# A change to a kernel

A Trainium2 kernel in Tile. Each change is traced through the code before it is run; then its result is given, and at the end why.

## The inputs

From the reference program:

~~~python
D_MODEL = 1024
BATCH = 1
SEQ = 256
DEPTH = 1
HEAD_DIM = 64
N_HEADS_MOBA = 8
N_HEADS_SB = 8
W_MOBA = N_HEADS_MOBA * HEAD_DIM
W_SB = N_HEADS_SB * HEAD_DIM
MOBA_BLOCK = 256
MOBA_TOPK = 3
Q_CHUNK = 128
PEER_HEADS = 8
PEER_NKEYS = 128
PEER_N_EXPERTS = PEER_NKEYS * PEER_NKEYS
PEER_QDIM = 256
PEER_HALF = PEER_QDIM // 2
PEER_TOPK = 16
PEER_TOK_CHUNK = 128
RMS_EPS = 1e-6
IN_SPLITS = [W_MOBA, W_MOBA, W_MOBA, W_SB, W_SB, W_SB, D_MODEL, D_MODEL]
IN_WIDTH = sum(IN_SPLITS)
kernel_name = "hybrid_moba_stickbreak_peer_block"
_drawn_inputs = setup_inputs
def setup_inputs(seed: int = 0) -> dict:
    key = jax.random.key(seed)
    ks = jax.random.split(key, 12)
    f32 = jnp.float32
    x = jax.random.normal(ks[0], (BATCH, SEQ, D_MODEL), f32)
    norm1_g = 1.0 + 0.01 * jax.random.normal(ks[1], (DEPTH, D_MODEL), f32)
    w_in = jax.random.normal(ks[2], (DEPTH, D_MODEL, IN_WIDTH), f32) * D_MODEL ** -0.5
    w_out_moba = jax.random.normal(ks[3], (DEPTH, W_MOBA, D_MODEL), f32) * W_MOBA ** -0.5
    w_out_sb = jax.random.normal(ks[4], (DEPTH, W_SB, D_MODEL), f32) * W_SB ** -0.5
    w_mix_out = jax.random.normal(ks[5], (DEPTH, D_MODEL, D_MODEL), f32) * D_MODEL ** -0.5
    norm2_g = 1.0 + 0.01 * jax.random.normal(ks[6], (DEPTH, D_MODEL), f32)
    peer_w_q = jax.random.normal(ks[7], (DEPTH, D_MODEL, PEER_HEADS * PEER_QDIM), f32) * D_MODEL ** -0.5
    peer_sub_keys = jax.random.normal(ks[8], (DEPTH, PEER_HEADS, 2, PEER_NKEYS, PEER_HALF), f32) * PEER_HALF ** -0.5
    peer_u = jax.random.normal(ks[9], (DEPTH, PEER_N_EXPERTS, D_MODEL), f32) * D_MODEL ** -0.5
    peer_v = jax.random.normal(ks[10], (DEPTH, PEER_N_EXPERTS, D_MODEL), f32) * PEER_HEADS ** -0.5
    final_norm_g = 1.0 + 0.01 * jax.random.normal(ks[11], (D_MODEL,), f32)
    return {"x": x, "norm1_g": norm1_g, "w_in": w_in, "w_out_moba": w_out_moba,
            "w_out_sb": w_out_sb, "w_mix_out": w_mix_out, "norm2_g": norm2_g,
            "peer_w_q": peer_w_q, "peer_sub_keys": peer_sub_keys, "peer_u": peer_u,
            "peer_v": peer_v, "final_norm_g": final_norm_g}
def setup_inputs(seed=0):
    import zlib
    import numpy as np
    out = dict(_drawn_inputs(seed))
    spreads = {}
    factors = {'norm1_g': 4.177, 'norm2_g': 17.073, 'final_norm_g': 32.009}
    for name, (base, spread) in spreads.items():
        noise = np.random.default_rng([zlib.crc32(name.encode()), seed]).standard_normal(out[name].shape)
        drawn = base * np.exp(spread * noise) if base else spread * noise
        out[name] = __import__('jax').numpy.asarray(drawn.astype(out[name].dtype))
    for name, factor in factors.items():
        out[name] = (out[name] * factor).astype(out[name].dtype)
    return out
~~~

## The kernel

This version passes the check below.

~~~python
from contextlib import ExitStack
import numpy as np
import concourse.bass as bass
import concourse.tile as tile
from concourse import mybir
from concourse._compat import with_exitstack
F32 = mybir.dt.float32
F32R = mybir.dt.float32r
BF = mybir.dt.bfloat16
U32 = mybir.dt.uint32
AF = mybir.ActivationFunctionType
ALU = mybir.AluOpType
AX = mybir.AxisListType
PSUM = bass.MemoryType.PSUM
D = 1024
T = 256
P = 128
NH = 8
EPS = 1e-6
NEG = -1.0e30
NB = 128
LAST = 3
WARM = 8
TOPK_RATE = 1.1
A_ACT = 2
PT = 128
SYNC = mybir.DependencyInfo(mybir.DependencyClass.Sync, mybir.DependencyReason.DATA)
TC_ARGS = dict(schedule_with_timeline_sim=True)
@with_exitstack
def block_kernel(ctx: ExitStack, tc, x, gt, gf_row, wf, skt, ut, v, consts, out):
    nc = tc.nc
    nc.scalar.preload_act_table_set("natural_log_exp_and_others")
    cp = ctx.enter_context(tc.tile_pool(name="const", bufs=1))
    rawp = ctx.enter_context(tc.tile_pool(name="raw", bufs=4))
    splp = ctx.enter_context(tc.tile_pool(name="split", bufs=2))
    psm = ctx.enter_context(tc.tile_pool(name="psm", bufs=4, space=PSUM))
    scp_stack = ctx.enter_context(ExitStack())
    scp = scp_stack.enter_context(tc.tile_pool(name="scores", bufs=1, side="right"))
    ident = cp.tile([P, P], F32, name="ident")
    iota = cp.tile([P, P], F32, name="iota")
    h = cp.tile([P, 2, D], F32, name="h")
    xh = cp.tile([P, 8, T], F32R, name="xh")
    xl = cp.tile([P, 8, T], F32R, name="xl")
    st = cp.tile([P, 32], F32, name="st")
    pcol = cp.tile([P, 1], F32, name="pcol")
    dp = ctx.enter_context(tc.tile_pool(name="dram", bufs=1, space=bass.MemoryType.DRAM))
    gd = dp.tile([P * NB * P, 1], F32, name="gd")
    gd3 = gd.rearrange("(j i t) c -> j (i t c)", j=P, i=NB)
    sc = [scp.tile([P, 16, P], F32, name=f"sc{tt}") for tt in range(2)]
    gts = cp.tile([P, 2, 8], F32, name="gts")
    nc.scalar.dma_start(gts, gt)
    nc.gpsimd.memset(ident, 0.0)
    nc.gpsimd.affine_select(ident, ident, pattern=[[-1, P]], compare_op=ALU.not_equal, fill=1.0, base=0,
                            channel_multiplier=1)
    def load_x(queue, c0, c1):
        for tt in range(2):
            queue.dma_start(h[:, tt, c0 * P:c1 * P], x[tt][:, c0 * P:c1 * P])
    load_x(nc.sync, 0, 2)
    load_x(nc.sync, 2, 4)
    fills = []
    fetched = 0
    def fetch(src):
        nonlocal fetched
        fetched += 1
        raw = rawp.tile([P, 1024], F32, name="raw", tag="raw")
        d = nc.sync.dma_start(raw, src)
        if fills and fetched % 2:
            with tc.issue_after(d.ins):
                fills.pop()()
        return raw
    ahead = rawp.tile([P, 2, 512], F32, name="raw", tag="raw")
    nc.scalar.dma_start(ahead[:, 0], wf[0][:, 0:512])
    load_x(nc.sync, 4, 8)
    nc.scalar.dma_start(ahead[:, 1], wf[0][:, 512:1024])
    zero = cp.tile([P, 512], BF, name="zero")
    nc.vector.memset(zero, 0.0)
    wu = psm.tile([P, 512], F32, name="pj", tag="pj")
    for i in range(WARM):
        nc.tensor.matmul(wu, zero[:, :P], zero, start=True, stop=True)
    last_hi = last_lo = None
    def split(src, shape, pool=splp, tag="w"):
        hi = pool.tile(shape, F32R, name=f"{tag}hi", tag=f"{tag}hi")
        nonlocal last_hi
        last_hi = nc.scalar.copy(hi, src)
        lo = pool.tile(shape, F32R, name=f"{tag}lo", tag=f"{tag}lo")
        nonlocal last_lo
        last_lo = nc.vector.tensor_sub(lo, src, hi.bitcast(F32))
        return hi, lo
    def load(src, shape, pool=splp):
        r = raw = fetch(src)
        if len(shape) == 3:
            r = raw.rearrange("p (a b) -> p a b", a=shape[1])
        return split(r, shape, pool)
    def mm3(o, terms, first=True, last=True):
        seq = [(ah, b) for ah, _, bh, bl in terms for b in (bh, bl)] + [(al, bh) for _, al, bh, _ in terms]
        for i, (a, b) in enumerate(seq):
            nc.tensor.matmul(o, a, b, start=first and i == 0, stop=last and i == len(seq) - 1)
    def proj_halves(idx, ah, al):
        ws = [load(wf[idx + i], [P, 8, P]) for i in range(2)]
        pss = [psm.tile([P, 512], F32, name="pj", tag="pj") for _ in range(2)]
        for c0 in (0, 4):
            for (wh, wl), ps in zip(ws, pss):
                mm3(ps[:, :T], [(wh[:, c], wl[:, c], ah[:, c], al[:, c]) for c in range(c0, c0 + 4)],
                    c0 == 0, c0 == 4)
        return [ps[:, :T] for ps in pss]
    def proj_t(idx, ah, al, parts=None):
        wh, wl = parts or load(wf[idx], [P, 8, P])
        ps = psm.tile([P, 512], F32, name="pj", tag="pj")
        mm3(ps[:, :T], [(wh[:, c], wl[:, c], ah[:, c], al[:, c]) for c in range(8)])
        return ps[:, :T]
    def rstd_of(ssq, r, t):
        nc.vector.tensor_scalar(ssq, ssq, 1.0 / D, EPS, op0=ALU.mult, op1=ALU.add)
        nc.scalar.activation(r, ssq, AF.Ln)
        nc.scalar.activation(r, r, AF.Exp, scale=-0.5)
        if r.shape[-1] == 1:
            nc.vector.scalar_tensor_tensor(t, r, ssq, r, op0=ALU.mult, op1=ALU.mult)
        else:
            nc.vector.tensor_mul(t, r, ssq)
            nc.vector.tensor_mul(t, t, r)
        nc.vector.tensor_scalar(t, t, -0.5, 1.5, op0=ALU.mult, op1=ALU.add)
        nc.vector.tensor_mul(r, r, t)
    with ExitStack() as fs:
        fp = fs.enter_context(tc.tile_pool(name="front", bufs=1))
        ap_ = fs.enter_context(tc.tile_pool(name="attn", bufs=3))
        ps2 = fs.enter_context(tc.tile_pool(name="ps2", bufs=2, space=PSUM))
        cst = fp.tile([P, 640], F32, name="cst")
        sks = fp.tile([P, 16, P], F32, name="sks")
        smask, dmask = cst[:, 0:128], cst[:, 128:512]
        negtri = fp.tile([P, P], F32R, name="negtri")
        zfill = fp.tile([P, 1024], F32, name="zfill")
        nc.gpsimd.memset(zfill, 0.0)
        negone = fp.tile([P, P], F32, name="negone")
        nc.gpsimd.memset(negone, -1.0)
        xt = fp.tile([P, 8, T], F32, name="xt")
        def turn(c0, n, oh, ol, tts=(0, 1)):
            dsts = []
            for tt in tts:
                tp = ps2.tile([P, 2, 4, P], F32, name="tp", tag="zz")[:, 0]
                for c in range(4):
                    nc.tensor.transpose(tp[:, c], h[:, tt, (c0 + c) * P:(c0 + c + 1) * P], ident)
                dst = (slice(None), slice(c0, c0 + 4), slice(tt * P, (tt + 1) * P))
                nc.vector.tensor_tensor(xt[dst], tp, gts[:, n, c0:c0 + 4].unsqueeze(2).to_broadcast([P, 4, P]),
                                        op=ALU.mult)
                dsts.append(dst)
            for dst in dsts:
                nc.scalar.copy(oh[dst], xt[dst])
                nc.vector.tensor_sub(ol[dst], xt[dst], oh[dst].bitcast(F32))
        def rows_factors(n, rb):
            o = 10 * n
            ssq = st[:, o:o + 4].rearrange("p (t f) -> p t f", t=2)
            r, t = st[:, o + 4:o + 6], st[:, o + 6:o + 8]
            nc.vector.tensor_add(t, ssq[:, :, 0], ssq[:, :, 1])
            rstd_of(t, r, st[:, o + 8:o + 10])
            ps = ps2.tile([P, 2, 512], F32, name="rb", tag="zz")[:, 0]
            for tt in range(2):
                dg = ap_.tile([P, P], F32, name="dg", tag="dg", bufs=2)
                nc.vector.tensor_scalar(dg, ident, r[:, tt:tt + 1], -1.0, op0=ALU.mult, op1=ALU.mult)
                nc.tensor.matmul(ps[:, tt * P:(tt + 1) * P], negone, dg, start=True, stop=True)
            nc.scalar.copy(rb, ps[:, :T])
            return [r[:, tt:tt + 1] for tt in range(2)]
        def squares(tt, half, n):
            sq = ap_.tile([P, 512], F32, name="sq", tag="pr0", bufs=2)
            o = 10 * n + 2 * tt + half
            return nc.scalar.activation(sq, h[:, tt, half * 512:(half + 1) * 512], AF.Square,
                                        accum_out=st[:, o:o + 1])
        rb1 = fp.tile([P, T], F32, name="rb1")
        with tc.manual_schedule(engines={mybir.EngineType.DVE, mybir.EngineType.Activation, mybir.EngineType.PE}):
            w0h = splp.tile([P, 8, P], F32R, name="whi", tag="whi")
            w0l = splp.tile([P, 8, P], F32R, name="wlo", tag="wlo")
            tps = [ps2.tile([P, 2, 2, T], F32, name="tp", tag="zz")[:, 0] for _ in range(2)]
            ps0 = psm.tile([P, 512], F32, name="pj", tag="pj")
            tps += [psm.tile([P, 2, T], F32, name="pj", tag="pj") for _ in range(2)]
            def turn_two(c):
                tp = tps[c // 2]
                for cc in range(2):
                    for tt in range(2):
                        nc.tensor.transpose(tp[:, cc, tt * P:(tt + 1) * P],
                                            h[:, tt, (c + cc) * P:(c + cc + 1) * P], ident)
                for cc in range(2):
                    nc.scalar.activation(xh[:, c + cc], tp[:, cc], AF.Copy, scale=gts[:, 0, c + cc:c + cc + 1])
                for cc in range(2):
                    nc.vector.scalar_tensor_tensor(xl[:, c + cc], tp[:, cc], gts[:, 0, c + cc:c + cc + 1],
                                                   xh[:, c + cc].bitcast(F32), op0=ALU.mult, op1=ALU.subtract)
            def w0_part(half, rest):
                cs = slice(4 * half, 4 * half + 4)
                w0 = ahead[:, half].rearrange("p (a b) -> p a b", a=4)
                if rest:
                    nc.vector.tensor_sub(w0l[:, cs], w0, w0h[:, cs].bitcast(F32))
                else:
                    nc.scalar.copy(w0h[:, cs], w0)
            def first_products(c, weights_rest):
                for a, b in ([(w0l, xh)] if weights_rest else [(w0h, xh), (w0h, xl)]):
                    nc.tensor.matmul(ps0[:, :T], a[:, c], b[:, c], start=b is xh and c == 0 and not weights_rest,
                                     stop=weights_rest and c == 7)
            turn_two(0)
            w0_part(0, False)
            turn_two(2)
            for c in (0, 1):
                first_products(c, False)
            turn_two(4)
            w0_part(0, True)
            w0_part(1, False)
            for c in (2, 3):
                first_products(c, False)
            turn_two(6)
            w0_part(1, True)
            for c in range(4):
                first_products(c, True)
            for c in range(4, 8):
                first_products(c, False)
            for c in range(4, 8):
                first_products(c, True)
            first = [ps0[:, :T], load(wf[1], [P, 8, P])]
            for tt in range(2):
                squares(tt, 0, 0)
                last = squares(tt, 1, 0)
        with tc.high_priority():
            r1 = rows_factors(0, rb1)
        with tc.issue_after(last.ins):
            nc.scalar.dma_start(cst, consts[:, 256:896])
        nc.scalar.copy(negtri, cst[:, 512:640])
        qk = {}
        vs = {}
        def qk_proj(name, base, scale):
            t = fp.tile([P, 4, T], F32, name=name)
            for m in range(4):
                if base + m == 0:
                    ps = first.pop(0)
                else:
                    ps = proj_t(base + m, xh, xl, first.pop(0) if first else None)
                nc.vector.scalar_tensor_tensor(t[:, m], ps, scale, rb1, op0=ALU.mult, op1=ALU.mult)
            qk[name] = t
        def pair_proj(idx0, ah, al, evac):
            pss = [psm.tile([P, 512], F32, name="pj", tag="pj") for _ in range(2)]
            for j in range(4):
                wh, wl = load(wf[idx0 + j], [P, 2, 512])
                for tt in range(2):
                    s = slice(tt * P, (tt + 1) * P)
                    for k, (a, w) in enumerate(((ah, wh), (al, wh), (ah, wl))):
                        for cc in range(2):
                            c = 2 * j + cc
                            nc.tensor.matmul(pss[tt], a[:, c, s], w[:, cc], start=k == 0 and c == 0,
                                             stop=k == 2 and c == 7)
            for tt in range(2):
                evac(tt, pss[tt])
        def v_proj(name, base):
            t = fp.tile([P, 2, 512], F32, name=name)
            pair_proj(base, xh, xl, lambda tt, ps: nc.scalar.activation(t[:, tt], ps, AF.Copy, scale=r1[tt]))
            vs[name] = t
        last_exp = None
        yh = {}
        yl = {}
        def pv(w, vt, yp, m):
            for s0, n, wc in ((0, 256, 0), (128, 128, 256)):
                for e in range(2):
                    c = (2 * m + e) * 64
                    nc.tensor.matmul(yp[e * 64:e * 64 + 64, s0:256], vt[:, s0 // 128, c:c + 64],
                                     w[:, e, wc:wc + n], start=s0 == 0, stop=s0 > 0)
            return yp
        def y_out(name, m, yp):
            nc.scalar.copy(yh[name][:, m], yp[:, :T])
            nc.vector.tensor_sub(yl[name][:, m], yp[:, :T], yh[name][:, m].bitcast(F32))
        def stick_pair(m):
            q, k, vt = qk["qb"], qk["kb"], vs["vb"]
            zz = ps2.tile([P, 2, 512], F32, name="z", tag="zz")
            z = zz[:, :, :384]
            for e in range(2):
                r = slice(e * 64, e * 64 + 64)
                nc.tensor.matmul(z[:, e, 0:256], k[r, m, 0:128], q[r, m, :],
                                 start=True, stop=False, skip_group_check=True)
            for e in range(2):
                r = slice(e * 64, e * 64 + 64)
                nc.tensor.matmul(z[:, e, 256:384], k[r, m, 128:256], q[r, m, 128:256],
                                 start=False, stop=False, skip_group_check=True)
            for b in (0, 256):
                zd = z[:, :, b:b + P]
                nc.vector.tensor_tensor(zd, zd, smask.unsqueeze(1).to_broadcast([P, 2, P]), op=ALU.add)
            t = ap_.tile([P, 2, 384], F32, name="t", tag="t", bufs=2)
            nc.scalar.activation(t, z, AF.Abs)
            nc.scalar.activation(t, t, AF.Exp, scale=-1.0)
            nc.scalar.activation(t, t, AF.Ln, bias=1.0)
            sp = ap_.tile([P, 2, 384], F32, name="sp", tag="sp", bufs=2)
            nc.vector.scalar_tensor_tensor(sp, z, 0.0, t, op0=ALU.max, op1=ALU.add)
            sph = ap_.tile([P, 2, 384], F32R, name="sph", tag="sph", bufs=1)
            nc.scalar.copy(sph, sp)
            spl = ap_.tile([P, 2, 384], F32R, name="spl", tag="spl", bufs=1)
            nc.vector.tensor_sub(spl, sp, sph.bitcast(F32))
            for e in range(2):
                nc.tensor.matmul(z[:, e, 128:256], negone, sp[:, e, 256:384], start=False, stop=False,
                                 skip_group_check=True)
            for e in range(2):
                nc.tensor.matmul(z[:, e], negtri, sph[:, e], start=False, stop=False, skip_group_check=True)
                nc.tensor.matmul(z[:, e], negtri, spl[:, e], start=False, stop=True, skip_group_check=True)
            w = ap_.tile([P, 2, 384], F32, name="w", tag="w", bufs=2)
            nonlocal last_exp
            last_exp = nc.scalar.activation(w, z, AF.Exp)
            return pv(w, vt, zz[:, 0], m)
        def moba_pair(m):
            q, k, vt = qk["qa"], qk["ka"], vs["va"]
            ss = ps2.tile([P, 2, 512], F32, name="s", tag="zz")
            for n, (qs, ks, o) in enumerate((((128, 256), (0, 256), 128), ((0, 128), (0, 128), 0))):
                for e in range(2):
                    r = slice(e * 64, e * 64 + 64)
                    nc.tensor.matmul(ss[:, e, o:o + ks[1]], q[r, m, qs[0]:qs[1]], k[r, m, 0:ks[1]],
                                     start=True, stop=True)
            s = ap_.tile([P, 2, 384], F32, name="sb", tag="sp", bufs=2)
            for e in range(2):
                nc.vector.scalar_tensor_tensor(s[:, e], dmask, 2.0 ** -(2 * m + e + 1), ss[:, e, :384],
                                               op0=ALU.mult, op1=ALU.add)
            mx = ap_.tile([P, 4, 2], F32, name="mx", tag="mx")
            blocks = (slice(0, 128), slice(128, 384))
            for b, bs in enumerate(blocks):
                nc.vector.tensor_reduce(mx[:, b], s[:, :, bs], AX.X, ALU.max, negate=True)
            p = ap_.tile([P, 2, 384], F32, name="p", tag="t", bufs=2)
            nonlocal last_exp
            for b, bs in enumerate(blocks):
                for e in range(2):
                    last_exp = nc.scalar.activation(p[:, e, bs], s[:, e, bs], AF.Exp, bias=mx[:, b, e:e + 1],
                                                    accum_out=mx[:, 2 + b, e:e + 1])
            nc.vector.reciprocal(mx[:, 2:4], mx[:, 2:4])
            for b, bs in enumerate(blocks):
                for e in range(2):
                    nc.vector.tensor_scalar(p[:, e, bs], p[:, e, bs], mx[:, 2 + b, e:e + 1], None, op0=ALU.mult)
            pt = ps2.tile([P, 2, 512], F32, name="pt", tag="zz")
            for e in range(2):
                for b in range(3):
                    nc.tensor.transpose(pt[:, e, b * P:(b + 1) * P], p[:, e, b * P:(b + 1) * P], ident)
            w = ap_.tile([P, 2, 384], F32, name="w", tag="w", bufs=2)
            nc.vector.tensor_copy(w, pt[:, :, :384])
            return pv(w, vt, pt[:, 0], m)
        def heads(name, fn):
            yh[name] = fp.tile([P, 4, T], F32R, name=f"yh{name}")
            yl[name] = fp.tile([P, 4, T], F32R, name=f"yl{name}")
            for m in range(4):
                y_out(name, m, fn(m))
        qk_proj("qb", 0, 0.125)
        qk_proj("kb", 4, 1.0)
        v_proj("vb", 8)
        heads("b", stick_pair)
        with tc.issue_after(last_exp.ins):
            nc.scalar.dma_start(iota, consts[:, 128:256])
            nc.scalar.dma_start(sks, skt)
            nc.scalar.dma_start(pcol, consts[:, 1152:1153])
            fills.extend(lambda i=i: nc.sync.dma_start(gd3[:, 1024 * i:1024 * (i + 1)], zfill) for i in range(16))
        qk_proj("qa", 12, 0.125)
        qk_proj("ka", 16, 1.0)
        v_proj("va", 20)
        heads("a", moba_pair)
        gate = {}
        gstack = ExitStack()
        gpool = gstack.enter_context(tc.tile_pool(name="gates", bufs=1, side="right"))
        for name, base in (("a", 24), ("b", 32)):
            gtile = gpool.tile([P, 8, T], F32, name=f"gate{name}")
            for m in range(8):
                ps = proj_t(base + m, xh, xl)
                nc.vector.tensor_mul(gtile[:, m], ps, rb1)
            gate[name] = gtile
        mh = fp.tile([P, 8, T], F32R, name="mh")
        ml = fp.tile([P, 8, T], F32R, name="ml")
        for j in range(4):
            prod = []
            for n, name in enumerate(("a", "b")):
                wh, wl = load(wf[40 + 4 * n + j], [P, 4, T])
                ps = psm.tile([P, 512], F32, name="pj", tag="pj")
                for bl in range(2):
                    cs = slice(bl * P, (bl + 1) * P)
                    mm3(ps[:, bl * T:(bl + 1) * T],
                        [(wh[:, c, cs], wl[:, c, cs], yh[name][:, c], yl[name][:, c]) for c in range(4)])
                g = gate[name][:, 2 * j:2 * j + 2]
                with tc.issue_after(last_exp.ins), tc.issue_after(last_hi.ins):
                    sig = nc.scalar.activation(g, g, AF.Sigmoid)
                pr = ap_.tile([P, 512], F32, name="pr", tag=f"pr{n}", bufs=2)
                nc.vector.tensor_mul(pr.rearrange("p (a b) -> p a b", a=2),
                                     gate[name][:, 2 * j:2 * j + 2], ps.rearrange("p (a b) -> p a b", a=2))
                prod.append(pr)
            nc.vector.tensor_add(prod[0], prod[0], prod[1])
            pr3 = prod[0].rearrange("p (a b) -> p a b", a=2)
            dst = (slice(None), slice(2 * j, 2 * j + 2))
            nc.scalar.copy(mh[dst], pr3)
            nc.vector.tensor_sub(ml[dst], pr3, mh[dst].bitcast(F32))
        with tc.issue_after(sig.ins):
            nc.scalar.preload_act_table_set("natural_log_exp_and_others")
        gstack.close()
        upool = fs.enter_context(tc.tile_pool(name="un", bufs=1, side="right"))
        uh = upool.tile([P, 8, T], F32R, name="uh")
        ul = upool.tile([P, 8, T], F32R, name="ul")
        rb2 = fp.tile([P, T], F32, name="rb2")
        for half in range(2):
            hs = slice(half * 512, (half + 1) * 512)
            def residual(tt, ps):
                nc.vector.tensor_add(h[:, tt, hs], h[:, tt, hs], ps)
                turn(4 * half, 1, uh, ul, (tt,))
            pair_proj(48 + 4 * half, mh, ml, residual)
            for tt in range(2):
                squares(tt, half, 1)
        with tc.high_priority():
            rows_factors(1, rb2)
        early = proj_halves(56, uh, ul)
        for m0 in range(0, 16, 4):
            sp2 = ps2.tile([P, 2, 4, P], F32, name="sps", tag="zz")
            sps = [sp2[:, tt] for tt in range(2)]
            qts = []
            for mm in range(4):
                m = m0 + mm
                ps = early.pop(0) if early else proj_t(56 + m, uh, ul)
                if mm % 2 == 0:
                    qt2 = ap_.tile([P, 512], F32, name="qt", tag=f"pr{mm // 2}", bufs=2)
                qt = qt2[:, mm % 2 * T:(mm % 2 + 1) * T]
                nc.vector.tensor_mul(qt, ps, rb2)
                qts.append(qt)
            for mm, qt in enumerate(qts):
                for tt in range(2):
                    nc.tensor.matmul(sps[tt][:, mm], qt[:, tt * P:(tt + 1) * P], sks[:, m0 + mm],
                                     start=True, stop=True)
            for tt in range(2):
                nc.scalar.copy(sc[tt][:, m0:m0 + 4], sps[tt])
            if m0 == 0:
                for c0 in range(0, 8, 2):
                    cs2 = slice(c0, c0 + 2)
                    nc.vector.tensor_mul(xt[:, cs2], xt[:, cs2], rb2.unsqueeze(1).to_broadcast([P, 2, T]))
                    nc.scalar.copy(xh[:, cs2], xt[:, cs2])
                    nc.vector.tensor_sub(xl[:, cs2], xt[:, cs2], xh[:, cs2].bitcast(F32))
    assert not fills
    wp = ctx.enter_context(tc.tile_pool(name="wbig", bufs=1))
    W = wp.tile([P, NB, T], F32, name="W")
    xsp = gqp = None
    scattered = []
    with ExitStack() as us:
        if True:
            up = us.enter_context(tc.tile_pool(name="upool", bufs=1))
            psg = us.enter_context(tc.tile_pool(name="psg", bufs=3, space=PSUM))
            pst = us.enter_context(tc.tile_pool(name="pst", bufs=1, space=PSUM))
            iT = up.tile([P, PT], F32, name="iT")
            niT = up.tile([P, PT], F32, name="niT")
            jT = up.tile([P, PT], F32, name="jT")
            gT = up.tile([P, PT], F32, name="gT")
            gS = up.tile([P, P], F32, name="gS")
            iS = up.tile([P, P], U32, name="iS")
            rows16 = up.tile([P, 16, 16], BF, name="rows16")
            r16 = W[:, 94:96, 128:256]
            nc.scalar.dma_start(r16, consts[:, 896:1152].rearrange("p (a b) -> p a b", a=2))
            nc.vector.tensor_copy(rows16.rearrange("p a b -> p (a b)").rearrange("p (a b) -> p a b", a=2), r16)
            def row(r, dt=F32, n=P):
                a = W[:, r, 128:128 + n]
                return a if dt == F32 else a.bitcast(dt)
            def best16(rows, cost):
                for n in range(2):
                    k = slice(8 * n, 8 * n + 8)
                    for vals, pos, src in rows:
                        nc.vector.max(vals[:, k], src)
                    for vals, pos, src in rows:
                        nc.vector.max_index(pos[:, k], vals[:, k], src)
                    if n == 0:
                        for vals, pos, src in rows:
                            nc.vector.match_replace(src, vals[:, k], src, -3.4e38)
                        yield 6 * cost
                yield 4 * cost
            def scatter():
                before = []
                for hd in range(NH):
                    now = []
                    for k in range(16 * hd, 16 * hd + 16):
                        d = nc.gpsimd.indirect_dma_start(gd[:, :], bass.IndirectOffsetOnAxis(ap=iS[:, k:k + 1], axis=0),
                                                         gS[:, k:k + 1], None, compute_op=ALU.add)
                        if now:
                            tc.declare_no_dep(d.ins, group=f"head{hd}", reason="the 16 places of a head differ")
                        for q in before:
                            tc.add_manual_dep(d.ins, q, SYNC, reason="places of the head before")
                        tc.add_to_no_dep_group(f"head{hd}", d.ins)
                        now.append(d.ins.name)
                    before = now
                scattered.extend(before)
            def topk_steps():
                sv = W[:, 64:66, 128:256]
                si = W[:, 66:68, 128:256].bitcast(U32)
                sx = [W[:, 96 + 8 * pp:104 + 8 * pp, 128:256].bitcast(BF) for pp in range(2)]
                cs, cpos = row(70), row(71, U32)
                cd = W[:, 72:80, 128:194]
                ge, sm = row(80), row(81, n=NH)
                rr, yy, yz, ab = row(82, U32), row(83, U32), row(84, U32), row(85, BF)[:, 0:P]
                eq = W[:, 86:94, 128:256].bitcast(BF)
                eq4 = eq.rearrange("p h (c k) -> p h c k", c=16)
                h4 = lambda t: t.rearrange("p (h k) -> p h k", h=NH)
                for tt in (1, 0):
                    for hd in range(NH):
                        k16 = slice(hd * 16, (hd + 1) * 16)
                        yield from best16([(sv[:, pp, k16], si[:, pp, k16], sc[tt][:, 2 * hd + pp])
                                           for pp in range(2)], 0.205)
                    sv4 = sv.rearrange("p c (h k) -> p c h k", h=NH)
                    for off, a0, na, wd in ((0, 0, 1, 16), (16, 1, 2, 8), (32, 3, 4, 4), (48, 7, 9, 2)):
                        nc.vector.tensor_tensor(
                            cd[:, :, off:off + na * wd].rearrange("p h (a b) -> p h a b", a=na),
                            sv4[:, 0, :, a0:a0 + na].unsqueeze(3).to_broadcast([P, NH, na, wd]),
                            sv4[:, 1, :, 0:wd].unsqueeze(2).to_broadcast([P, NH, na, wd]), op=ALU.add)
                    yield 1.0
                    for h0 in range(0, NH, 2):
                        k16 = [slice(hd * 16, (hd + 1) * 16) for hd in (h0, h0 + 1)]
                        pp, hh = h0 // 4, 4 * (h0 // 2 % 2)
                        nc.scalar.copy(sx[pp][:, hh:hh + 4].rearrange("p h (c k) -> p h c k", c=16),
                                       h4(si[:, pp])[:, hh:hh + 4].unsqueeze(3).to_broadcast([P, 4, 16, 16]))
                        yield from best16([(cs[:, k], cpos[:, k], cd[:, h0 + n]) for n, k in enumerate(k16)], 0.14)
                    cs3, ge3 = h4(cs), h4(ge)
                    nc.vector.tensor_tensor(ge3, cs3, cs3[:, :, 0:1].to_broadcast([P, NH, 16]), op=ALU.subtract)
                    nc.scalar.activation(ge, ge, AF.Exp)
                    nc.vector.tensor_scalar(rr, cpos, 4, None, op0=ALU.logical_shift_right)
                    nc.vector.tensor_scalar(yy, cpos, 15, 16, op0=ALU.bitwise_and, op1=ALU.bitwise_or)
                    nc.vector.tensor_tensor(yy, yy, rr, op=ALU.logical_shift_left)
                    yield 0.7
                    nc.vector.tensor_reduce(sm, ge3, AX.X, ALU.add)
                    nc.vector.reciprocal(sm, sm)
                    nc.vector.tensor_tensor(ge3, ge3, sm.unsqueeze(2).to_broadcast([P, NH, 16]), op=ALU.mult)
                    yield 0.5
                    res = [ge]
                    for pp in range(2):
                        if pp == 0:
                            nc.vector.tensor_scalar(yz, yy, 4, None, op0=ALU.logical_shift_right)
                            nc.vector.tensor_scalar(ab, yz, -1.0, None, op0=ALU.add)
                        else:
                            nc.vector.tensor_scalar(yz, yy, 15, None, op0=ALU.bitwise_and)
                            nc.vector.tensor_tensor(yz, yz, rr, op=ALU.logical_shift_right)
                            nc.vector.tensor_copy(ab, yz)
                        nc.vector.tensor_tensor(eq4, h4(ab).unsqueeze(2).to_broadcast([P, NH, 16, 16]),
                                                rows16.unsqueeze(1).to_broadcast([P, NH, 16, 16]), op=ALU.is_equal)
                        yield 1.6
                        nc.vector.tensor_tensor(eq, eq, sx[pp], op=ALU.mult)
                        yield 1.1
                        o = row(68 + pp)
                        for n in (8, 4, 2):
                            nc.vector.tensor_tensor(eq4[:, :, 0:n], eq4[:, :, 0:n], eq4[:, :, n:2 * n], op=ALU.add)
                        nc.vector.tensor_tensor(h4(o), eq4[:, :, 0], eq4[:, :, 1], op=ALU.add)
                        res.append(o)
                        yield 1.4
                    if tt == 1:
                        nc.vector.tensor_copy(gS, ge)
                        nc.vector.scalar_tensor_tensor(res[0], res[2], float(P), res[1], op0=ALU.mult, op1=ALU.add)
                        nc.vector.tensor_scalar(iS, res[0], float(P), pcol, op0=ALU.mult, op1=ALU.add)
                        scatter()
                        yield 1.0
                        continue
                    for r, dst in zip(res, (gT, iT, jT)):
                        tp = pst.tile([P, 4, P], F32, name="tpk", tag="tp")
                        nc.tensor.transpose(tp[:, 0], r, ident)
                        nc.scalar.copy(dst, tp[:, 0])
                        if dst is iT:
                            nc.scalar.mul(niT, tp[:, 0], -1.0)
                    yield 0.0
            def g_build(g):
                gp = psg.tile([P, 4, P], F32, name="gp", tag="gp")
                A = abp.tile([P, 4, P], F32, name="A", tag="A")
                B = abp.tile([P, 4, P], F32, name="B", tag="B")
                for q in range(4):
                    t = 4 * g + q
                    if q < A_ACT:
                        nc.scalar.activation(A[:, q], iota, AF.Abs, bias=niT[:, t:t + 1])
                    else:
                        nc.vector.tensor_scalar(A[:, q], iota, iT[:, t:t + 1], None, op0=ALU.is_equal)
                    nc.vector.tensor_scalar(B[:, q], iota, jT[:, t:t + 1], gT[:, t:t + 1],
                                            op0=ALU.is_equal, op1=ALU.mult)
                nc.scalar.activation(A[:, 0:A_ACT], A[:, 0:A_ACT], AF.Relu, bias=1.0, scale=-1.0)
                for q in range(4):
                    nc.tensor.matmul(gp[:, q], B[:, q], A[:, q], start=True, stop=True)
                return gp.rearrange("p t i -> p i t")
            def g_use(g, gv, n):
                ts_ = slice(4 * g, 4 * g + 4)
                nc.vector.tensor_tensor(W[:, :n, ts_], W[:, :n, ts_], gv[:, :n], op=ALU.mult)
                if n < NB:
                    nc.scalar.copy(W[:, n:, ts_], gv[:, n:])
            def late(b, ge, nd):
                nc.vector.tensor_tensor(W[:, b, :nd], W[:, b, :nd], ge[:, :nd], op=ALU.mult)
            abp = None
            items = topk_steps()
            spent = 0.0
            built = used = 0
            pend = []
            with tc.manual_schedule(engines={mybir.EngineType.DVE}):
                nxt = load(ut[0], [P, 8, P])
                for b in range(NB):
                    u_h, u_l = nxt
                    ps = psm.tile([P, 512], F32, name="pj", tag="pj")
                    mm3(ps[:, :T], [(u_h[:, c], u_l[:, c], xh[:, c], xl[:, c]) for c in range(8)])
                    if b + 1 < NB:
                        nxt = load(ut[b + 1], [P, 8, P])
                    todo, pend = pend, []
                    for f in todo:
                        f(b)
                    nd = 4 * used
                    if True:
                        gl = nc.scalar.activation(W[:, b, nd:T], ps[:, nd:T], AF.Gelu)
                    if nd > 0:
                        ge = abp.tile([P, T], F32, name="gel", tag="gel")
                        gl = nc.scalar.activation(ge[:, :nd], ps[:, :nd], AF.Gelu)
                        pend.append(lambda n, b=b, ge=ge, nd=nd: late(b, ge, nd))
                    if items is not None:
                        while spent < TOPK_RATE * (b + 1):
                            c = next(items, None)
                            if c is None:
                                items = None
                                first = b + 1
                                scp_stack.close()
                                xsp = ctx.enter_context(tc.tile_pool(name="xsplit", bufs=2, side="right"))
                                gqp = ctx.enter_context(tc.tile_pool(name="gq", bufs=2, side="right"))
                                abp = us.enter_context(tc.tile_pool(name="ab", bufs=2, side="right"))
                                break
                            spent += c
                    elif built < PT // 4 and built * (NB - 3 - first) <= (b - first) * (PT // 4):
                        gv = g_build(built)
                        def use(n, g=built, gv=gv):
                            nonlocal used
                            g_use(g, gv, n)
                            used = g + 1
                        pend.append(use)
                        built += 1
                for f in pend:
                    f(NB)
            assert built == used == PT // 4
            with tc.issue_after(gl.ins):
                nc.scalar.preload_act_table_set("natural_log_exp_and_others")
    with tc.tile_pool(name="vpool", bufs=1) as vp, tc.tile_pool(name="psv", bufs=1, space=PSUM) as psv:
        gf = vp.tile([P, D], F32, name="gf")
        nc.scalar.dma_start(gf, gf_row.partition_broadcast(P))
        gq = [None]
        def weigh(b):
            if b % 2 == 0:
                gq[0] = gqp.tile([P, 2, P], F32, name="gq", tag="gq")
                ld = nc.gpsimd.dma_start(gq[0], gd3[:, b * P:(b + 2) * P].rearrange("j (i t) -> j i t", i=2))
                for q in scattered:
                    tc.add_manual_dep(ld.ins, q, SYNC, reason="all weights are in their places")
            with tc.issue_after(last_lo.ins):
                nc.vector.tensor_mul(W[:, b, PT:], W[:, b, PT:], gq[0][:, b % 2])
        acc = [[psv.tile([P, 512], F32, name=f"acc{tt}{hf}") for hf in range(2)] for tt in range(2)]
        def products(b, tt, hf, parts, order):
            v_h, v_l, w_h, w_l = parts
            s = slice(tt * P, (tt + 1) * P)
            hs = slice(hf * 512, (hf + 1) * 512)
            lhs, rhs = ((w_h, v_h), (w_l, v_h), (w_h, v_l))[order]
            nc.tensor.matmul(acc[tt][hf], lhs[:, s], rhs[:, hs], start=order == 0 and b == 0,
                             stop=order == 2 and b == NB - 1)
        def finish(tt):
            o = rawp.tile([P, D], F32, name="o", tag="raw")
            q = 20 + 4 * tt
            for hf in range(2):
                hs = slice(hf * 512, (hf + 1) * 512)
                nc.vector.tensor_add(h[:, tt, hs], h[:, tt, hs], acc[tt][hf])
                nc.scalar.activation(o[:, hs], h[:, tt, hs], AF.Square, accum_out=st[:, q + hf:q + hf + 1])
            ha, hb, r = h[:, tt, :512], h[:, tt, 512:], st[:, q + 2:q + 3]
            nc.vector.tensor_mul(ha, ha, gf[:, :512])
            nc.vector.tensor_add(st[:, q:q + 1], st[:, q:q + 1], st[:, q + 1:q + 2])
            rstd_of(st[:, q:q + 1], r, st[:, q + 3:q + 4])
            nc.scalar.activation(o[:, :512], ha, AF.Copy, scale=r)
            nc.vector.scalar_tensor_tensor(o[:, 512:], hb, r, gf[:, 512:], op0=ALU.mult, op1=ALU.mult)
            nc.scalar.dma_start(out[tt][:, :512], o[:, :512])
            nc.sync.dma_start(out[tt][:, 512:], o[:, 512:])
        kept = []
        for b in range(NB):
            last = b >= NB - LAST + 2
            weigh(b)
            parts = (*load(v[b], [P, D], vp if last else splp), *split(W[:, b], [P, T], vp if last else xsp, "x"))
            if b < NB - LAST:
                for tt in range(2):
                    for order in range(3):
                        for hf in range(2):
                            products(b, tt, hf, parts, order)
            else:
                kept.append((b, parts))
        for tt in range(2):
            for hf in range(2):
                for b, parts in kept:
                    for order in range(3):
                        products(b, tt, hf, parts, order)
            finish(tt)
def _consts():
    a = np.arange(P)
    strict = np.where(a[:, None] < a[None, :], 0.0, NEG)
    dm = np.zeros((P, 384))
    dist = np.where(a[None, :] <= a[:, None], a[None, :] - a[:, None], NEG)
    dm[:, 0:128] = dist
    dm[:, 128:256] = a[None, :] - a[:, None] - 128
    dm[:, 256:384] = dist
    negtri = np.where(a[:, None] >= a[None, :], -1.0, 0.0)
    rows16 = np.repeat(np.arange(16), 16)
    return np.concatenate([np.eye(P), np.tile(a, (P, 1)), strict, dm, negtri, np.tile(rows16, (P, 1)), a[:, None]],
                          axis=1).astype(np.float32)
def _layout(inp):
    f = {k: np.asarray(a) for k, a in inp.items()}
    w = f["w_in"][0]
    def cols(wm):
        n = wm.shape[1] // P
        return wm.reshape(8, P, n, P).transpose(2, 1, 0, 3).reshape(n, P, 1024)
    def halves(wm):
        return wm.reshape(4, 2, P, 512).transpose(0, 2, 1, 3).reshape(4, P, 1024)
    def outs(wm):
        return wm.reshape(4, P, 4, 256).transpose(2, 1, 0, 3).reshape(4, P, 1024)
    qa, ka, va, qb, kb, vb = (w[:, i * 512:(i + 1) * 512] for i in range(6))
    wm = f["w_mix_out"][0]
    wf = np.concatenate([
        cols(qb), cols(kb), halves(vb), cols(qa), cols(ka), halves(va),
        cols(w[:, 3072:4096]), cols(w[:, 4096:5120]),
        outs(f["w_out_moba"][0]), outs(f["w_out_sb"][0]),
        halves(wm[:, :512]), halves(wm[:, 512:]), cols(f["peer_w_q"][0])], axis=0)
    return {
        "x": f["x"].reshape(2, P, D),
        "gt": np.stack([f["norm1_g"][0].reshape(8, P), f["norm2_g"][0].reshape(8, P)]).transpose(2, 0, 1),
        "gf": f["final_norm_g"].reshape(1, D),
        "wf": wf,
        "skt": f["peer_sub_keys"][0].reshape(16, P, P).transpose(2, 0, 1),
        "ut": f["peer_u"][0].reshape(NB, P, 8, P).transpose(0, 3, 2, 1).reshape(NB, P, 1024),
        "v": f["peer_v"][0].reshape(NB, P, D),
        "consts": _consts(),
    }
def kernel(**inputs):
    import concourse.bacc as _bacc
    from concourse.bass_utils import run_bass_kernel_spmd as _run
    nc = _bacc.Bacc("TRN2", target_bir_lowering=False, num_devices=1)
    arrays, args = {}, []
    for name, a in _layout(inputs).items():
        a = np.ascontiguousarray(a)
        arrays[f"in_{name}_dram"] = a
        args.append(nc.dram_tensor(f"in_{name}_dram", a.shape, mybir.dt.from_np(a.dtype), kind="ExternalInput").ap())
    args.append(nc.dram_tensor("out_0_dram", (2, P, D), F32, kind="ExternalOutput").ap())
    with tile.TileContext(nc, **TC_ARGS) as tc:
        block_kernel(tc, *args)
    r = _run(nc, [arrays], core_ids=[0])
    return r.results[0]["out_0_dram"].reshape(1, T, D)
~~~

## The check

Each version is built for the chip and then run in the instruction-level simulator with its race detector on. The run must end, and the outputs must be finite and agree with the reference within bounds. A version can fail by a data race, a semaphore race, a deadlock, NaN or inf, wrong values, a read of memory that it has not written, or a refusal by the build. The simulator fills memory that was never written with NaN and refuses most reads of bytes that still belong to an earlier tile. Tile gives a tile its slot at its first write; tiles of one tag take their slots in the order in which the code first writes them, while other ready work may be reordered; a deadlock over slots is found when the kernel is built.

## Change 1, to the kernel above

~~~diff
--- before.py
+++ after.py
@@ -214,8 +214,8 @@
             for tt in range(2):
                 squares(tt, 0, 0)
                 last = squares(tt, 1, 0)
-        with tc.high_priority():
-            r1 = rows_factors(0, rb1)
+                r1 = rows_factors(0, rb1)
+            first.append(load(wf[2], [P, 8, P]))
         with tc.issue_after(last.ins):
             nc.scalar.dma_start(cst, consts[:, 256:896])
         nc.scalar.copy(negtri, cst[:, 512:640])
~~~

### Trace

1. The diff, in order.
   - Hunk line A removes `with tc.high_priority():` and its call. It puts `r1 = rows_factors(0, rb1)` at the depth of `squares(tt, 0, 0)`, so the call is in the body of `for tt in range(2)`, inside the manual schedule for DVE, Activation and PE. It touches `st` columns 0 to 9, `rb1`, `dg` (2 slots), and `zz` of `ps2` (2 slots).
   - Hunk line B adds `first.append(load(wf[2], [P, 8, P]))` after the loop, still inside the manual schedule. It touches `raw` (4 slots), `whi` and `wlo` (2 slots each), and the list `first`.

2. Does line B hand the right weights to the right projection? `first` starts as `[ps0[:, :T], load(wf[1], ...)]` and becomes three long.
   - In `qk_proj("qb", 0, 0.125)`, m=0 pops `ps0`. m=1 passes the wf[1] pair as `parts`, and m=2 passes the wf[2] pair.
   - At m=3 the list is empty, so `parts` is None and `load(wf[3])` runs. Later projections, such as `kb` at base 4, also find it empty.
   - No weight is skipped or used twice, so the indices agree.

3. Can the early load deadlock over slots? The `whi` order is w0h, wf[1], wf[2], so wf[2] needs the slot of w0h.
   - The last readers of w0h and w0l are the `first_products` calls, all written before the loop, so PE reaches them without anything from line B.
   - wf[1] remains in the other slot until m=1, and wf[3] is first written after that use is written.
   - `raw` has ahead, wf[1] and wf[2] in three of its four slots.
   - No cycle appears here.

4. Can the two calls of line A block on `zz` or `dg`? `tps[0]` and `tps[1]` hold both `zz` slots. They are released by the reads in `turn_two(0)` and `turn_two(2)`, all earlier in the manual order.
   - Call one then takes one slot and call two the other.
   - Each call makes two `dg` tiles. Call two reuses the slots after the first call's matmuls have read them.
   - On Activation the sequence is squares of tt=0, Ln, Exp, copy to `rb1`, then squares of tt=1. The copy waits for PE, whose two matmuls wait only for DVE's `dg` and GpSimd's `negone`. The chain ends.

5. What does each call read? With n=0, `o` is 0. `ssq = st[:, 0:4].rearrange("p (t f) -> p t f", t=2)`, so `ssq[:, :, 0]` is columns 0 and 2 and `ssq[:, :, 1]` is columns 1 and 3.
   - `squares` writes column `10 * n + 2 * tt + half`.
   - First trip, tt=0: `squares(0, 0, 0)` writes column 0 and `squares(0, 1, 0)` writes column 1. Then comes `nc.vector.tensor_add(t, ssq[:, :, 0], ssq[:, :, 1])`.
   - Last trip, tt=1: columns 2 and 3 are written, and only then does the second call follow.

6. Who writes columns 2 and 3 before the first call's add? `st` is a `const` tile with no memset. The only writers of those columns are the tt=1 squares, which follow in program order. Tile therefore makes them wait for the add (a write after a read), and the DVE order is fixed by the manual schedule. No schedule can put the writes first.
   - The simulator fills never-written bytes with NaN, so `t[:, 1]`, which is `st` column 9, becomes NaN on all 128 partitions.

7. How far does it spread? `rstd_of` carries the NaN through the tensor_scalar, Ln and Exp into `r[:, 1]`, column 5. `dg` for tt=1 is ident times `r` times -1, and NaN times zero is NaN. The matmul with `negone` fills `ps[:, 128:256]` with NaN, and the copy carries it into `rb1[:, 128:256]`.

8. Does the second call erase it? Call two rewrites columns 4 to 9, both halves of its PSUM tile with `start=True`, and all of `rb1`. `r1` is rebound to the same columns. No consumer of `rb1` or `r1` stands between the two calls, so the final output would carry correct factors. The NaN is nevertheless produced on the way, in five or more instructions.

9. Do the double writes race? `rb1` and `st` are each tracked by Tile, and the second writes are ordered behind the first reads. Every operand is the same kind as in the earlier single call, on the same engines, and `last` is still the tt=1 square.

10. Weighing: line B is sound. Line A reads `st` columns 2 and 3 one trip too early on every schedule. That read of unwritten bytes shows in the simulator as NaN in the first DVE add of the row factors, well before any output. The forecast is a failure by NaN on the way. The nearest alternative is the same event reported as a read of unwritten memory.

Verdict before the run: it produces NaN or inf (chance of passing: 6 in 100).

### Result

The version read memory that it had not written, or went out of bounds.

~~~text
RuntimeError: Attempt to read data for sbuf tensor st_76 (id: 11) accessed memory that's partially uninitialized
~~~

## Trying a fix

Steps 5 and 6 found it: the message's `st_76` is the tile `st`, and its uninitialized part is columns 2 and 3, read by the first call's `tensor_add`. The call must follow the whole loop; one indentation level supplies that and keeps the manual schedule.

~~~diff
--- before.py
+++ after.py
@@ -215,5 +215,5 @@
                 squares(tt, 0, 0)
                 last = squares(tt, 1, 0)
-                r1 = rows_factors(0, rb1)
+            r1 = rows_factors(0, rb1)
             first.append(load(wf[2], [P, 8, P]))
         with tc.issue_after(last.ins):
~~~

All four squares now precede the one `rows_factors(0, rb1)`, so columns 0 to 3 of `st` are written. The call stays inside the manual schedule, ahead of the wf[2] load. The remaining risk is a fixed order that blocks on a slot: `zz` is freed by `turn_two(0)` and `turn_two(2)`, `dg` needs two of two slots, and `whi` and `wlo` are freed by earlier products. No cycle shows, so a pass is likely. Chance of passing: 93 in 100.

The patched version passed the check.

The run confirms that all four columns of `st` are written before the single call; the patched version was not run on a chip. The patch cures the fault and keeps the manual-schedule placement and the early wf[2] load. It gives up only the repeated call in the loop, whose second run redid both rows' factors. `rows_factors(1, rb2)` already follows both halves' squares, so nothing else needs mending. Neither of the two hunk lines was tested alone.

## Why change 1 failed

The rule that decides the case is the check's own: a read by a VectorE instruction, such as this `tensor_add`, of memory that the version has not written fails, even where a later write replaces every result of that read. `rows_factors` takes all four sums of squares in one call. Before the change it stood after the whole loop, so both trips had filled their columns.

On a chip (not run) the first call would compute from stale bytes, but nothing uses its results. The second call rewrites `st` columns 4 to 9 and all of `rb1`, and its matmuls use `start=True`, so the final factors would be right. Only the checker objects.

The trace in hindsight. The cause was right, but the outcome was named as NaN where the run refused the read; step 10 held that only as the nearest alternative. Steps 5 and 6 decided it.

- Step 6 is false in "`t[:, 1]`, which is `st` column 9": in `rows_factors`, `t` is `st[:, o + 6:o + 8]`, so `t[:, 1]` is column 7. Its "becomes NaN" did not occur, because the read stopped the run.
- Step 7's spread was never reached.
- Step 8 is false in "The NaN is nevertheless produced on the way": the run stopped at the read, with no NaN reported. Step 10 is false in the same way in "shows in the simulator as NaN".

The patched version keeps the wf[2] load and the call inside the manual schedule, without `high_priority`. Its pass shows that the early load of steps 2 and 3 is sound beside a single call. The failing version, with both calls, was built before its run stopped, and a deadlock over slots is found at the build, so step 4's claim that two calls do not deadlock over slots also stands.

To carry over. When a call moves into a loop that fills its input piece by piece, list the columns written by the end of the first trip and compare them with every column the call reads. A later trip that overwrites the result does not excuse the early read in the simulator.
